# A change to a kernel

A Trainium2 kernel in raw Bass. Each change is traced through the code before it is run; then its result is given, and at the end why.

## The inputs

From the reference program:

~~~python
D_MODEL = 1024
BATCH = 1
SEQ = 256
DEPTH = 2
CTX_LEN = 256
GRID_W = 64
N_MIXERS = 2
FFN_DIM = 2816
N_FOURIER_GROUPS = 4
FOURIER_GROUP_DIM = D_MODEL // N_FOURIER_GROUPS
RET_HEADS = 4
RET_QK_DIM = D_MODEL // RET_HEADS
RET_V_DIM = 2 * D_MODEL // RET_HEADS
RET_QK_TOTAL = RET_HEADS * RET_QK_DIM
RET_V_TOTAL = RET_HEADS * RET_V_DIM
RET_IN_DIM = 2 * RET_QK_TOTAL + 2 * RET_V_TOTAL
RET_CHUNK = 128
ROPE_BASE = 10000.0
N_MOD = 9
NORM_EPS = 1e-6
N_FOURIER_LAYERS = (DEPTH + N_MIXERS - 1) // N_MIXERS
N_RET_LAYERS = DEPTH // N_MIXERS
D_FF = 2816
HG_DK = 128
HG_HEADS = D_MODEL // HG_DK
HG_DV = D_MODEL // HG_HEADS
HG_WK = HG_HEADS * HG_DK
HG_WV = HG_HEADS * HG_DV
HG_CHUNK = 64
ATT_PATTERNS = ((128, 1), (512, 4), (2048, 16))
ATT_GROUPS = 3
ATT_HEADS = 4
ATT_DH = 128
ATT_W = ATT_GROUPS * ATT_HEADS * ATT_DH
ATT_OUT = ATT_HEADS * ATT_DH
ROPE_THETA = 10000.0
EPS = 1e-6
P_IN = sum(SPLIT_SIZES)
_drawn_inputs = setup_inputs
def setup_inputs(seed=0):
    out = dict(first_inputs(seed))
    for name, value in second_inputs(seed + 1).items():
        if name != "x":
            out[name + "_2"] = value
    return out
def setup_inputs(seed=0):
    import zlib
    import numpy as np
    out = dict(_drawn_inputs(seed))
    spreads = {}
    factors = {'ada_b': 2.926,
     'norm_g': 4.055,
     'four_b': 8.0,
     'hgrn_lb_logits_2': 3.436,
     'attn_q_norm_2': 8.0,
     'attn_k_norm_2': 8.0}
    for name, (base, spread) in spreads.items():
        noise = np.random.default_rng([zlib.crc32(name.encode()), seed]).standard_normal(out[name].shape)
        drawn = base * np.exp(spread * noise) if base else spread * noise
        out[name] = __import__('jax').numpy.asarray(drawn.astype(out[name].dtype))
    for name, factor in factors.items():
        out[name] = (out[name] * factor).astype(out[name].dtype)
    return out
~~~

## The kernel

This version passes the check below. Parts that the changes do not touch are left out, as marked.

~~~python
from contextlib import ExitStack
import numpy as np
import concourse.bass as bass
from concourse import mybir
F32 = mybir.dt.float32
F32R = mybir.dt.float32r
I32 = mybir.dt.int32
ALU = mybir.AluOpType
ACT = mybir.ActivationFunctionType
AXX = mybir.AxisListType.X
ds = bass.ds
P = 128
D = 1024
DC = D // P
# ... lines 15 to 19 left out
SLOTS = 4
# ... lines 21 to 27 left out
GRID_W = 64
LEVELS = (1, 2, 4, 8, 16, 32, 64)
def constants():
# ... lines 31 to 34 left out
    row = np.repeat(np.arange(SEQ // GRID_W, dtype=np.float32), GRID_W)
    col = np.tile(np.arange(GRID_W, dtype=np.float32), SEQ // GRID_W)
    inv = (np.float32(10000.0) ** (-np.arange(64, dtype=np.float32) / np.float32(64))).astype(np.float32)
    a1 = np.concatenate([row[:, None] * inv, col[:, None] * inv], 1).T
# ... lines 39 to 54 left out
    return dict(dft=f(dft), rope1=f(rope1), rope2=f(rope2), dist=f(dist), amask=f(amask),
                hmask=np.ascontiguousarray(hmask), ident=f(np.eye(P)))
def build(nc, A, out, stop=None):
    const = {k: nc.inline_tensor(v, name=f"const_{k}") for k, v in constants().items()}
    const = {k: (v.ap() if hasattr(v, "ap") and callable(v.ap) else v) for k, v in const.items()}
    phases, order = {}, []
    def phase(name, units, ks, blocks):
        assert units % SLOTS == 0
        first = sum(p["rounds"] for p in phases.values())
        phases[name] = dict(name=name, first=first, rounds=units // SLOTS, ks=ks, blocks=blocks)
# ... lines 65 to 68 left out
    ADA_ROWS = {"a00": [(0, j) for j in range(2, 8)], "a01": [(0, 8)] + [(1, j) for j in range(5)],
                "a10": [(1, j) for j in range(5, NMOD)]}
    ROW_SLOT = (3, 13, 22, 31, 41, 50)
    ada_units, row_number = [], {}
    def ada_source(l, j, k):
        return A["ada_w"][l][k * P:(k + 1) * P, j * D:(j + 1) * D]
    def ffn_phases(tag, gate, up, down):
        c0 = 0
        for half, n in enumerate(HALVES):
# ... lines 78 to 82 left out
        for i, (l, j) in enumerate(ADA_ROWS.get(tag, [])):
            row_number[l, j] = len(row_number)
            for k in range(DC):
                ada_units.append((l, j, k, SLOTS * phases[f"{tag}gu0"]["first"] + ROW_SLOT[i] + k))
# ... lines 87 to 101 left out
    for l in range(DEPTH):
# ... lines 103 to 105 left out
        for n, units, c0 in (("hq", 8, 0), ("hf", 8, 8), ("att_qk", 24, 32), ("hi", 8, 16), ("att_v", 12, 56), ("hg", 8, 24)):
            phase(f"{n}{l}", units, DC, columns(w, 0, DC, c0))
# ... lines 108 to 112 left out
    steps = []
    count = dict(norm=0, ffn=0, t=0, hi=0, lo=0, sq=0, ss=0, src="x_in")
    def norm(T, gain, mod, mode):
        a = dict(n=count["norm"], src=count["src"], T=T, gain=gain, mod=mod, mode=mode, t0=count["t"],
                 hi0=count["hi"], lo0=count["lo"], streams=T // SEQ, sq0=count["sq"],
                 act_from=0 if count["src"] == "x_fin" else DC - 1)
        a["ss"] = count["ss"]
        count["sq"] += DC - a["act_from"]
        count["ss"] += a["act_from"] > 0
        if a["n"] == 0:
            steps.append(("first", a))
        steps.append(("norm", a))
        count["norm"] += 1
# ... lines 126 to 131 left out
    def ffn(tag, T, mod, nrm):
        steps.append(("ffn", dict(tag=tag, f=count["ffn"], T=T, mod=mod, norm=nrm)))
        count["ffn"] += 1
        count["src"] = tag + "dn1"
    def mixer_order():
        units = [(ph, it, s) for ph, n in (("hq", 2), ("hf", 2), ("att_qk", 6), ("hi", 2), ("att_v", 3), ("hg", 2),
                                           ("gates", 4), ("br_b", 2)) for it in range(n) for s in range(SLOTS)]
        side = [[] for _ in units]
# ... lines 140 to 152 left out
        for half in range(2):
            put(QK + 35 + half, "values", half)
# ... lines 155 to 170 left out
        for hh in range(AH):
            u = HG + 2 + 5 * hh
            for d, kind in ((0, "scores"), (0, "maxima"), (1, "probs"), (2, "scale"), (3, "turn_probs"), (4, "attend"),
                            (4, "attended")):
                put(u + d, kind, hh)
        for (ph, it, s), items in zip(units, side):
            yield "unit", ph, it, s
            yield from items
# ... lines 179 to 181 left out
    for l in range(DEPTH):
        T2 = 2 * SEQ if l == 0 else SEQ
        ffn(f"a{l}0", 2 * SEQ, (l, 2), norm(2 * SEQ, None, (l, 0), "split"))
        a = norm(2 * SEQ, None, (l, 1), "plain" if l == 0 else "split")
        steps.append(("fourier" if l == 0 else "retention", dict(norm=a)))
        count["src"] = "four" if l == 0 else "ret_out"
        ffn(f"a{l}1", T2, (l, 8), norm(T2, None, (l, 2), "split"))
    norm(SEQ, V_FIN, None, "x")
    count["src"] = "x_fin"
    for l in range(DEPTH):
        ffn(f"b{l}0", SEQ, None, norm(SEQ, V_N1 + DC * l, None, "split2"))
        steps.append(("mixer", dict(l=l, norm=norm(SEQ, V_NM + DC * l, None, "split2"))))
        count["src"] = f"wout{l}"
        ffn(f"b{l}1", SEQ, None, norm(SEQ, V_N2 + DC * l, None, "split2"))
    final_src = count["src"]
    if stop is not None:
        steps = steps[:stop]
        last = {"ffn": lambda a: a["tag"] + "dn1", "fourier": lambda a: "four",
                "retention": lambda a: "ret_out", "mixer": lambda a: f"wout{a['l']}"}
        ends = [last[k](a) for k, a in steps if k in last]
        for name in order[order.index(ends[-1]) + 1:]:
            del phases[name]
            order.remove(name)
        final_src = ends[-1]
    with ExitStack() as ctx:
        def sb(name, shape, dt=F32):
            return ctx.enter_context(nc.sbuf_tensor(name, shape, dt))
        def sem(name):
            return ctx.enter_context(nc.semaphore(name))
        KMAX = max(HALVES)
        raw = [sb(f"raw{s}", [P, KMAX, P]) for s in range(SLOTS)]
        ident = sb("ident", [P, P])
        ones = sb("ones", [P, P])
# ... lines 215 to 220 left out
        square = sb("square", [P, 512])
        sumsq = sb("sumsq", [P, 512])
# ... lines 223 to 229 left out
        mv = sb("mv", [P, 2, 2])
        rroot = sb("rroot", [P, 2])
        smax = sb("smax", [P, 2, 2])
        ssum = sb("ssum", [P, 2])
        base = -(-nc.sbuf_base // 64) * 64
        block_kib = 4 * SLOTS * KMAX * P // 1024
        whi_all, wlo_all = [nc.alloc_sbuf_tensor_at(n, [P, SLOTS, KMAX, P], F32R, offset=base + 1024 * block_kib * i)
                            for i, n in enumerate(("whi_all", "wlo_all"))]
        w_f32 = [nc.alloc_sbuf_tensor_at(f"w_f32_{i}", [P, SLOTS, KMAX, P], F32, offset=base + 1024 * block_kib * i)
                 for i in range(2)]
        whi = [whi_all[:, s, :, :] for s in range(SLOTS)]
        wlo = [wlo_all[:, s, :, :] for s in range(SLOTS)]
        base += 2 * 1024 * block_kib
        room = nc.sbuf_usable_end - base
        def at(name, shape, kib, dt=F32):
            size = 4 * int(np.prod(shape[1:]))
            assert kib * 1024 + size <= room, (name, kib, size, room)
            return nc.alloc_sbuf_tensor_at(name, shape, dt, offset=base + int(kib * 1024))
        x = at("x", [P, DC, 512], 0)
        xn_hi = at("xn_hi", [P, DC, 512], 16, F32R)
        xn_lo = at("xn_lo", [P, DC, 512], 32, F32R)
        h_hi = at("h_hi", [P, KMAX, 512], 48, F32R)
        h_lo = at("h_lo", [P, KMAX, 512], 72, F32R)
        t_full = at("t_full", [P, DC, 512], 48)
        rows = at("rows", [P, 3, P], 48)
# ... lines 255 to 260 stand in the diff
        four_a = at("four_a", [P, 4, 4, 512], 64)
        dft = at("dft", [P, 2, 768], 96)
        z_hi = at("z_hi", [P, 16, SEQ], 48, F32R)
        z_lo = at("z_lo", [P, 16, SEQ], 64, F32R)
        r_q = at("r_q", [P, 2, SEQ], 80)
        r_k = at("r_k", [P, 2, 512], 82)
        r_vf = at("r_vf", [P, 4, 512], 86)
        r_yn = at("r_yn", [P, 2, 512], 86)
        r_z = at("r_z", [P, 4, SEQ], 90)
        r_v = at("r_v", [P, 4, 512], 94)
        r_g = at("r_g", [P, 4, SEQ], 102)
        r_m = at("r_m", [P, 4, SEQ], 106)
        r_p = at("r_p", [P, 4, SEQ], 110)
        dist = at("dist", [P, SEQ], 114)
        rope1 = at("rope1", [P, 2, SEQ], 115)
        r_t = at("r_t", [P, 4, SEQ], 117)
        x2 = at("x2", [P, DC, SEQ], 0)
        xn2_hi = at("xn2_hi", [P, DC, SEQ], 8, F32R)
        xn2_lo = at("xn2_lo", [P, DC, SEQ], 16, F32R)
        h2_hi = at("h2_hi", [P, KMAX, SEQ], 24, F32R)
        h2_lo = at("h2_lo", [P, KMAX, SEQ], 36, F32R)
        t2_full = at("t2_full", [P, DC, SEQ], 24)
        sq_fin = at("sq_fin", [P, DC, SEQ], 32)
        g_q = at("g_q", [P, HH, SEQ], 24)
        g_pr = at("g_pr", [P, HH, SEQ], 32)
        g_k = at("g_k", [P, HH, SEQ], 40)
# ... lines 287 to 297 left out
        a_rr = [square[:, u * SEQ:(u + 1) * SEQ] for u in range(2)]
# ... lines 299 to 306 left out
        m_hi = at("m_hi", [P, DC, SEQ], 76, F32R)
        m_lo = at("m_lo", [P, DC, SEQ], 84, F32R)
        m_f = [at(f"m_f{p}", [P, SEQ], 92 + p) for p in range(2)]
        m_t = [at(f"m_t{p}", [P, SEQ], 94 + p) for p in range(2)]
        tok_out = at("tok_out", [P, 2, D], 24)
        a_v = [w[:, 0:AG, DC:KMAX, :] for w in w_f32]
        def g_v(t, half):
            return raw[2 * t + half][:, DC:KMAX, :]
        onehot = mod[:].rearrange("p l j k s -> p (l j k s)")[:, 0:2 * P - 1]
        bank = [ctx.enter_context(nc.psum_tensor(f"bank{i}", [P, 512], F32)) for i in range(8)]
        landed = [sem(f"landed{s}") for s in range(SLOTS)]
        hi_done = [sem(f"hi_done{s}") for s in range(SLOTS)]
        lo_done = [sem(f"lo_done{s}") for s in range(SLOTS)]
        mm_done = [sem(f"mm_done{s}") for s in range(SLOTS)]
        bank_free = [sem(f"bank_free{s}") for s in range(SLOTS)]
        h_rounded = [sem(f"h_rounded{p}") for p in range(2)]
        h_done = [sem(f"h_done{p}") for p in range(2)]
        in_sem = sem("in_sem")
        x_landed = sem("x_landed")
        lg_landed = sem("lg_landed")
        trig_landed = sem("trig_landed")
        first_landed = [sem(f"first_landed{i}") for i in range(2 * DC)]
        first_mm = sem("first_mm")
        first_c = sem("first_c")
        first_cols = sem("first_cols")
# ... lines 332 to 337 stand in the diff
        vec_ready = sem("vec_ready")
        silc = sem("silc")
        x_t = sem("x_t")
        x_in = sem("x_in")
        x_fin = sem("x_fin")
        ss_done = sem("ss_done")
        stat = sem("stat")
        sq_act = sem("sq_act")
        rooted = sem("rooted")
        rstd_done = sem("rstd_done")
        rstd_spread = sem("rstd_spread")
        t_done = sem("t_done")
        xhi = sem("xhi")
        xn = sem("xn")
        plain = sem("plain")
        links = {e: sem(f"link_{e}") for e in ("dve", "act", "pool")}
        f_a, f_ae, f_aed, f_b, f_hi, f_lo = [sem(f"four_{n}") for n in ("a", "a_sb", "a_sb_dve", "b", "hi", "lo")]
        rt = {k: sem(f"ret_{k}") for k in ("qk", "kctx", "vf", "vt", "v", "dm", "expo", "s", "p", "y", "var", "root",
                                           "yn", "yt", "z", "zlo")}
        att = {k: sem(f"att_{k}") for k in ("vf", "vt", "v", "sq", "ss", "rt", "rr", "sp", "tk", "rope", "s", "mx",
                                            "ex", "rs", "p", "pt", "pte", "o", "ohi", "olo")}
        hg = {k: sem(f"hg_{k}") for k in ("d", "mm", "cp", "x", "xe", "o", "oe", "sq", "ss", "rt", "rr", "sp",
                                          "hm", "of", "ohi", "olo", "mf", "mhi", "mlo", "zero")}
        onehot_ready = sem("onehot_ready")
        lb_d = sem("lb_d")
# ... lines 363 to 382 left out
        class Link:
# ... lines 384 to 389 left out
            def after(self, n=None):
                self.eng.wait_ge(self.s, self.n if n is None else n)
        def rounds(eng, name, body, unroll=False):
            ph = phases[name]
            n, first = ph["rounds"], ph["first"]
            if unroll or n <= 2:
                for it in range(n - 1):
                    body(it + first, ph["ks"], it)
            else:
                with eng.Fori(0, n - 1) as it:
                    body(it + first, ph["ks"], it)
            body(n - 1 + first, next_ks[name], n - 1)
        def ada_slots(name, lag):
            s0 = SLOTS * phases[name]["first"]
            s1 = s0 + SLOTS * phases[name]["rounds"]
            return {slot + lag: (m, l, j, k) for m, (l, j, k, slot) in enumerate(ada_units) if s0 <= slot + lag < s1}
        def row_ends(name):
            return {g: u for g, u in ada_slots(name, 2).items() if u[3] == DC - 1}
# ... lines 408 to 410 left out
        def _(sp):
            def row(dst_tile, dst_row, src):
# ... lines 413 to 416 left out
            sp.dma_start(ident[:], const["ident"]).then_inc(in_sem, 16)
            row(0, V_AB0, r1(A["ada_b"][0]))
            row(0, V_NG, A["norm_g"].rearrange("l j (r p) -> (l j r) p", p=P))
            row(0, V_C, r1(A["c"][0]))
            row(1, 0, r1(A["ada_b"][1]))
            row(1, V_CC - P, r1(A["c_ctx"]))
            row(1, V_FIN - P, r1(A["final_g"]))
            row(1, V_FB - P, r1(A["four_b"][0]))
            row(1, V_N1 - P, r2(A["ffn1_norm_2"]))
            row(1, V_NM - P, r2(A["mix_norm_2"]))
            row(2, 0, r2(A["ffn2_norm_2"]))
            row(2, V_LB - 2 * P, r2(A["hgrn_lb_logits_2"]))
            row(2, V_ON - 2 * P, r2(A["hgrn_out_norm_2"]))
            row(2, V_QN - 2 * P, A["attn_q_norm_2"].rearrange("l g p -> (l g) p"))
            row(2, V_KN - 2 * P, A["attn_k_norm_2"].rearrange("l g p -> (l g) p"))
# ... lines 432 to 438 left out
            def load(name):
                ph = phases[name]
                extra = ada_slots(name, 6)
                def iteration(it):
                    r = it + ph["first"]
                    for s in range(SLOTS):
# ... lines 445 to 447 left out
                        if extra and SLOTS * r + s in extra:
                            m, l, j, k = extra[SLOTS * r + s]
                            if m >= 2:
                                sp.wait_ge(ada_used[m % 2], m // 2)
                            else:
                                sp.wait_ge(first_cols, 1)
                            sp.dma_start(ada_w[m % 2][:], ada_source(l, j, k)).then_inc(ada_landed[m % 2], 16)
                if extra or ph["rounds"] == 1 or ph["first"] == 0:
                    for it in range(ph["rounds"]):
                        iteration(it)
                else:
                    with sp.Fori(0, ph["rounds"]) as it:
                        iteration(it)
            for name in order:
                load(name)
                if name == order[0]:
                    sp.dma_start(dft[:], const["dft"]).then_inc(trig_landed, 16)
                    sp.dma_start(rope1[:], const["rope1"]).then_inc(trig_landed, 16)
                    sp.dma_start(dist[:], const["dist"]).then_inc(trig_landed, 16)
            sp.wait_ge(out_ready, 4)
            sp.dma_start(out[0].rearrange("(t p) d -> p t d", p=P), tok_out[:]).then_inc(out_sem, 16)
            sp.wait_ge(out_sem, 16)
        @block.tensor
        def _(pe):
            def block_mm(s, k, ks, T, hi, lo):
                o = bank[s][:, 0:T]
                pe.matmul(o, whi[s][:, k, :], hi, start=(k == 0), stop=False)
                pe.matmul(o, whi[s][:, k, :], lo, start=False, stop=False)
                return pe.matmul(o, wlo[s][:, k, :], hi, start=False, stop=(k == ks - 1))
# ... lines 477 to 487 stand in the diff
                ks, start = ph["ks"], 0
                tokens = T if callable(T) else (lambda s: T)
                reduces = row_ends(name)
                def one(it, first=False):
                    r = it + ph["first"]
                    if first and across:
                        for k0, k1 in [(k, k + 1) for k in range(ks // 2)] + [(ks // 2, ks)]:
                            for s in range(SLOTS):
                                if k0 == 0:
                                    slot_ready(s, r)
                                for k in range(k0, k1):
                                    if s == 0:
                                        for w in ready(k):
                                            pe.wait_ge(*w)
                                    mm = block_mm(s, k, ks, tokens(s), *moving(s, k))
                                if k1 == ks:
                                    mm.then_inc(mm_done[s], 1)
                        return
                    for s in range(SLOTS):
# ... lines 507 to 520 stand in the diff
                    one(0, True)
                    start = 1
                if reduces or ph["rounds"] - start == 1:
                    for it in range(start, ph["rounds"]):
                        one(it)
                elif ph["rounds"] > start:
                    with pe.Fori(start, ph["rounds"]) as it:
                        one(it)
            def pair(hi, lo, T):
                return lambda s, k: (hi[:, k, 0:T], lo[:, k, 0:T])
            def normed(a):
                hi, lo = (xn2_hi, xn2_lo) if a["mode"] == "split2" else (xn_hi, xn_lo)
                return pair(hi, lo, a["T"]), (lambda k: [(xn, a["lo0"] + k + 1)])
            pe.wait_ge(in_sem, 16 * n_inputs)
            pe.transpose(bank[4][:, 0:P], rows[:, 0, :], ident[:])
            pe.transpose(bank[4][:, P:2 * P], rows[:, 1, :], ident[:])
            pe.transpose(bank[4][:, 2 * P:2 * P + VEC3], rows[0:VEC3, 2, :], ident[0:VEC3, 0:VEC3]).then_inc(vec_t, 1)
            pe.wait_ge(vec_ready, 1)
            pe.wait_ge(first_c, 1)
            def first_unit(j, k):
                pe.wait_ge(first_landed[DC * j + k], 16)
                for half in range(2):
                    mm = pe.matmul(bank[half][0:4, :], first_cs[:, j, k, :],
                                   ada_first[DC * j + k][:, half * 512:(half + 1) * 512],
                                   start=(j == 0 and k == 0), stop=(j == 1 and k == DC - 1))
                    if j == 1 and k == DC - 1:
# ... lines 547 to 550 left out
            for k in range(DC):
                if k >= 4:
                    pe.wait_ge(x_in, k - 3)
                for t in range(4):
                    mm = pe.transpose(bank[4 + k % 4][:, t * P:(t + 1) * P], tok_in[:, t, k * P:(k + 1) * P], ident[:])
                mm.then_inc(x_t, 1)
            def fill(n):
                for _ in range(n):
                    pe.matmul(bank[6][:, 0:P], ident[:], ident[:], start=True, stop=True)
            def root_sum(a):
# ... lines 561 to 563 left out
                if a["act_from"]:
                    pe.wait_ge(ss_done, a["ss"] + 1)
                pe.wait_ge(sq_act, a["sq0"] + DC - a["act_from"])
                parts = ([sumsq] if a["act_from"] else []) + [square_tile(a, k) for k in range(a["act_from"], DC)]
                for c in range(tiles):
                    for n, part in enumerate(parts):
                        mm = pe.matmul(bank[4][:, c:c + 1], part[:, c * P:(c + 1) * P], ones[:, 0:1], start=(n == 0),
                                       stop=(n == len(parts) - 1))
                mm.then_inc(stat, 1)
            def root_spread(a):
# ... lines 574 to 576 left out
                for c in range(a["T"] // P):
                    mm = pe.matmul(bank[7][:, c * P:(c + 1) * P], rstd[:, c:c + 1].to_broadcast([P, P]), ident[:],
# ... lines 579 to 582 left out
            def do_first(a):
# ... lines 584 to 588 left out
                for half in range(2):
                    pe.wait_ge(bank_free[half], 1)
                    for c in range(4 * half, 4 * half + 4):
                        mm = pe.transpose(bank[5][:, 4 * c:4 * c + 4], ada_rows[0:4, c * P:(c + 1) * P], ident[0:4, 0:4])
# ... lines 593 to 598 left out
            def do_ffn(a):
                hi, lo = (h2_hi, h2_lo) if a["mod"] is None else (h_hi, h_lo)
                moving, ready = normed(a["norm"])
                for half in range(2):
                    linear(f"{a['tag']}gu{half}", moving, a["T"], ready if half == 0 else None,
                           a["T"] == 2 * SEQ and a["norm"]["n"] > 0)
# ... lines 605 to 607 left out
            def do_fourier(a):
# ... lines 609 to 621 left out
                for j in range(16):
                    g, lc, st = j // 4, j // 2 % 2, j % 2
# ... lines 624 to 626 left out
                    for c in range(2):
                        for part in range(2):
                            mm = pe.matmul(bank[4 + j % 4][:, 0:SEQ],
                                           four_a[:, 2 * st + c, g, part * SEQ + lc * P:part * SEQ + (lc + 1) * P],
# ... lines 631 to 634 left out
            def do_retention(a):
                _, ready = normed(a["norm"])
                for h in range(RH):
# ... lines 638 to 643 left out
                    for t in range(4):
# ... lines 645 to 649 left out
                        for e in range(4):
                            mm = pe.transpose(bank[4 + t][:, e * P:(e + 1) * P], r_vf[:, e, t * P:(t + 1) * P], ident[:])
# ... lines 652 to 669 left out
                    for b in range(2):
                        for e in range(2):
                            for i in range(2):
                                mm = pe.transpose(bank[6 + b][:, e * SEQ + i * P:e * SEQ + (i + 1) * P],
                                                  r_yn[:, i, (2 * b + e) * P:(2 * b + e + 1) * P], ident[:])
# ... lines 675 to 677 left out
            def do_mixer(a):
                l = a["l"]
                moving, ready = normed(a["norm"])
# ... lines 681 to 704 left out
                def row_sum(row, last, b, sq, s_):
                    pe.matmul(bank[b][:, 0:SEQ], onehot[:, P - 1 - row:2 * P - 1 - row], sq, start=(row == 0),
                              stop=(row == last)).then_inc(s_, 1)
                def row_spread(row, b, e, rr):
                    return pe.matmul(bank[b][:, e * SEQ:(e + 1) * SEQ], ident[:, row:row + 1].to_broadcast([P, P]), rr,
                                     start=True, stop=True)
                def sum_(c):
# ... lines 712 to 716 left out
                    row_sum(c % 12, 11, 7, a_sq[c % SLOTS], att["ss"])
# ... lines 718 to 729 left out
                def turn(i):
# ... lines 731 to 735 left out
                    for t in range(2):
                        for s in range(SLOTS):
                            mm = pe.transpose(bank[6 + t][:, s * P:(s + 1) * P], vfm[:, s, t * P:(t + 1) * P], ident[:])
# ... lines 739 to 758 left out
                def turn_probs(hh):
# ... lines 760 to 765 left out
                    for i, src in enumerate(flat):
                        mm = pe.transpose(bank[4 + i // 4][:, (i % 4) * P:(i % 4 + 1) * P], src, ident[:])
# ... lines 768 to 804 left out
                def values(half):
                    if half == 0:
                        pe.wait_ge(hg["xe"], 4 * (l + 1))
                        pe.wait_ge(att["v"], 10 * l + 4)
                    for h in range(4 * half, 4 * half + 4):
                        j, o = h // 2, (h % 2) * SEQ
                        if half and h % 2 == 0:
                            pe.wait_ge(hg["oe"], 4 * l + j - 1)
                        pe.matmul(bank[4 + j % 2][:, o:o + SEQ], g_v(0, h // 4)[:, h % 4, :],
                                  g_a[j][:, h % 2, 0:2, :], start=True, stop=False)
                        mm = pe.matmul(bank[4 + j % 2][:, o + P:o + SEQ], g_v(1, h // 4)[:, h % 4, :],
                                       g_a[j][:, h % 2, 2, :], start=False, stop=True)
                        if h % 2:
                            mm.then_inc(hg["o"], 1)
                def hsum(_):
                    pe.wait_ge(hg["oe"], 4 * l + 4)
                    pe.wait_ge(att["v"], turns[0])
                    for h in range(HH):
                        row_sum(h, HH - 1, 7, g_pr[:, h, :], hg["ss"])
# ... lines 824 to 830 left out
                steps_ = dict(unit=unit, sum=sum_, spread=spread, turn=turn, scores=scores, turn_probs=turn_probs,
                              attend=attend, pairs=pairs, cross=cross, values=values, hsum=hsum, hspread=hspread)
                for kind, *args in mixer_order():
                    if kind in steps_:
                        steps_[kind](*args)
# ... lines 836 to 838 left out
            do = dict(first=do_first, norm=do_norm, ffn=do_ffn, fourier=do_fourier,
                      retention=do_retention, mixer=do_mixer)
            for kind, a in steps:
                do[kind](a)
# ... lines 843 to 845 left out
            for t in range(2):
                for k in range(DC):
                    mm = pe.transpose(bank[4 + 2 * t + k // 4][:, (k % 4) * P:(k % 4 + 1) * P],
                                      xo[:, k, t * P:(t + 1) * P], ident[:])
# ... lines 850 to 852 left out
        def _(act):
# ... lines 854 to 859 left out
            def stream(name, evacuate=None):
                def body(r, ahead, it):
# ... lines 862 to 866 left out
                rounds(act, name, body)
# ... lines 868 to 891 left out
            def do_norm(a):
# ... lines 893 to 897 left out
                for k in range(DC):
                    for st in range(a["streams"]):
                        n += 1
                        act.wait_ge(t_done, n)
                        c = slice(st * SEQ, (st + 1) * SEQ)
# ... lines 903 to 906 left out
                        shift = mod[:, l, 3 * j, k, st:st + 1]
# ... lines 908 to 915 left out
            def do_ffn(a):
                T = a["T"]
# ... lines 918 to 927 left out
            def do_fourier(a):
                take_dft(3)
                for j in range(16):
                    act.wait_ge(f_b, j + 1)
                    k, st = j // 2, j % 2
                    act.copy(xn_hi[:, k, st * SEQ:(st + 1) * SEQ], bank[4 + j % 4][:, 0:SEQ]).then_inc(f_hi, 1)
                stream("four")
            def do_retention(a):
                for h in range(RH):
# ... lines 937 to 948 left out
                    def values(it, s, r):
                        if h and s == 0:
                            act.wait_ge(rt["yt"], 2 * h)
                            act.wait_ge(rt["zlo"], h)
                        act.copy(r_vf[:, s, :], bank[s][:]).then_inc(rt["vf"], 1)
                        act.wait_ge(rt["vf"], 4 * h + s + 1)
                        act.nop().then_inc(bank_free[s], 1)
                    stream(f"ret_v{h}", values)
# ... lines 957 to 964 left out
            def do_mixer(a):
# ... lines 966 to 970 left out
                def take_qk(s, c, r):
                    if 24 * l + c >= SLOTS:
                        act.wait_ge(att["ss"], 24 * l + c - SLOTS + 1)
# ... lines 974 to 989 left out
                def unit(ph, it, s):
# ... lines 991 to 995 left out
                    split_hi(s, r + 1, p["ks"] if it + 1 < p["rounds"] else next_ks[p["name"]])
                def root_(u):
                    act.wait_ge(att["ss"], 24 * l + 12 * (u + 1))
# ... lines 999 to 1037 left out
                def hroot(_):
                    act.wait_ge(hg["ss"], HH * (l + 1))
# ... lines 1040 to 1045 left out
                for kind, *args in mixer_order():
                    if kind in steps_:
                        steps_[kind](*args)
                p = phases[f"br_a{l}"]
                for it in range(p["rounds"]):
                    r = p["first"] + it
                    for s in range(SLOTS):
                        act.wait_ge(mm_done[s], r + 1)
                        split_hi(s, r + 1, p["ks"] if it + 1 < p["rounds"] else next_ks[p["name"]])
                        k = SLOTS * it + s
                        act.wait_ge(hg["mf"], DC * l + k + 1)
                        act.copy(m_hi[:, k, :], m_f[k % 2][:]).then_inc(hg["mhi"], 1)
                stream(f"wout{l}")
            do = dict(first=do_first, norm=do_norm, ffn=do_ffn, fourier=do_fourier,
                      retention=do_retention, mixer=do_mixer)
            for kind, a in steps:
                do[kind](a)
        @block.vector
        def _(dve):
            link = Link(dve, links["dve"])
            tt, stt, tsc = dve.tensor_tensor, dve.scalar_tensor_tensor, dve.tensor_scalar
            def split_lo(s, r, ks):
                if ks is None:
                    return
                dve.wait_ge(hi_done[s], r + 1)
                tt(wlo[s][:, 0:ks, :], raw[s][:, 0:ks, :], whi[s][:, 0:ks, :].bitcast(F32),
                   ALU.subtract).then_inc(lo_done[s], 1)
            def ada_unit(m, l, j, k):
                w, b = ada_w[m % 2], m % 2
                dve.wait_ge(ada_landed[b], 16 * (m // 2 + 1))
                if k:
                    dve.wait_ge(ada_sum, m)
                    dve.wait_ge(ada_used[1 - b], (m - 1) // 2 + 1)
                    stt(ada_acc[0][:], w[:], sil_c[:, k, 0:1], ada_acc[0][:], ALU.mult, ALU.add).then_inc(ada_sum, 1)
                    i = stt(ada_acc[1][:], w[:], sil_c[:, k, 1:2], ada_acc[1][:], ALU.mult, ALU.add)
                else:
# ... lines 1082 to 1087 stand in the diff
                link(tt(row, cols, bias.unsqueeze(2).broadcast_to([P, DC, 2]), ALU.add))
                link.after()
                if j % 3 == 1:
                    g = vec[:, V_NG + (3 * l + j // 3) * DC:V_NG + (3 * l + j // 3 + 1) * DC]
                    link(stt(row, row, 1.0, g.unsqueeze(2).broadcast_to([P, DC, 2]), ALU.add, ALU.mult))
                if j in (2, 8):
                    link(tsc(row, row, 0.5, None, ALU.mult))
# ... lines 1095 to 1100 stand in the diff
                        if evacuate is not None:
                            evacuate(it, s, r)
                        split_lo(s, r + 1, ahead)
                        if ends and SLOTS * r + s in ends:
# ... lines 1105 to 1113 stand in the diff
                dve.nop().then_inc(bank_free[s], 1)
            link(dve.memset(first_cs[:], 0.0))
            link.after()
# ... lines 1117 to 1122 stand in the diff
            def lower_bounds():
                dve.wait_ge(vec_ready, 1)
                l0, l1 = vec[:, V_LB:V_LB + HH], vec[:, V_LB + HH:V_LB + 2 * HH]
                link(tt(lbt[:, 0, :], l0, l1, ALU.max))
                link.after()
                tt(lbt[:, 1, :], l0, lbt[:, 0, :], ALU.subtract)
                tt(lbt[:, 2, :], l1, lbt[:, 0, :], ALU.subtract).then_inc(lb_d, 1)
                dve.wait_ge(lb_exp, 1)
                link(tt(lbt[:, 3, :], lbt[:, 1, :], lbt[:, 2, :], ALU.add))
                link.after()
                link(dve.reciprocal(lbt[:, 0, :], lbt[:, 3, :]))
                link(dve.memset(lb[:, 0, :], 0.0))
                link.after()
                link(tt(lb[:, 1, :], lbt[:, 2, :], lbt[:, 0, :], ALU.mult))
                link.after()
                link(tsc(lb1[:], lb[:], -1.0, 1.0, ALU.mult, ALU.add))
                dve.wait_ge(lg_landed, 16)
                link(tsc(lgb[:, 0:2, :].rearrange("p a b -> p (a b)"), lg[:], -1.0, None, ALU.mult))
                link.after()
                link(tt(lg[:], lg[:], lgb[:, 0:2, :].rearrange("p a b -> p (a b)"), ALU.min))
                link.after()
                link(tsc(lgb[:, 0, :], lg[:, 4:8], -1.0, None, ALU.mult))
                for c in range(2):
                    link(tsc(lgb[:, 1 + c, :], lg[:, 0:4], float(SEQ - P * c), None, ALU.mult))
                    link(tsc(lgb[:, 3 + c, :], lg[:, 4:8], float(SEQ + P * c), None, ALU.mult))
                link.after()
# ... lines 1149 to 1159 left out
            def do_norm(a):
# ... lines 1161 to 1173 left out
                def low(k):
                    for st in range(a["streams"]):
                        c = slice(st * SEQ, (st + 1) * SEQ)
                        dve.wait_ge(xhi, a["hi0"] + a["streams"] * k + st + 1)
                        if a["mode"] == "split2":
                            i = tt(lo[:, k, c], t[:, k, c], hi[:, k, c].bitcast(F32), ALU.subtract)
                        else:
                            l, j = a["mod"]
                            i = stt(lo[:, k, c], t[:, k, c], mod[:, l, 3 * j, k, st:st + 1], hi[:, k, c].bitcast(F32),
                                    ALU.add, ALU.subtract)
                    i.then_inc(xn, 1)
                for k in range(DC):
                    for st in range(a["streams"]):
                        c = slice(st * SEQ, (st + 1) * SEQ)
                        if a["mod"] is None:
                            g = vec[:, a["gain"] + k:a["gain"] + k + 1]
                        else:
                            l, j = a["mod"]
                            g = mod[:, l, 3 * j + 1, k, st:st + 1]
# ... lines 1193 to 1199 left out
            def residual(xt, s, k, T, gate):
                for st in range(T // SEQ):
                    c = slice(st * SEQ, (st + 1) * SEQ)
                    g = gate(k, st)
                    i = stt(xt[:, k, c], bank[s][:, c], g, xt[:, k, c], ALU.mult, ALU.add)
                i.then_inc(bank_free[s], 1)
            def do_ffn(a):
                T = a["T"]
                for half in range(2):
# ... lines 1209 to 1216 left out
                    if a["mod"] is None:
                        xt, gate = x2, lambda k, st: 0.5
                    else:
                        l, j = a["mod"]
                        xt, gate = x, lambda k, st: mod[:, l, j, k, st:st + 1]
                    stream(f"{a['tag']}dn{half}", lambda it, s, r: residual(xt, s, SLOTS * it + s, T, gate), True)
            def do_fourier(a):
# ... lines 1224 to 1232 left out
                def add(it, s, r):
                    k = SLOTS * it + s
                    for st in range(2):
                        c = slice(st * SEQ, (st + 1) * SEQ)
                        link(tsc(t_full[:, k, c], bank[s][:, c], vec[:, V_FB + k:V_FB + k + 1], mod[:, 0, 5, k, st:st + 1],
                                 ALU.add, ALU.mult))
                    link.after()
                    tt(x[:, k, :], x[:, k, :], t_full[:, k, :], ALU.add).then_inc(bank_free[s], 1)
                stream("four", add, True)
            def do_retention(a):
                cos, sin = rope1[:, 0, :], rope1[:, 1, :]
                for h in range(RH):
                    if h:
                        dve.wait_ge(rt["y"], 2 * h)
                    for c in range(2):
                        tsc(r_m[:, c, :], dist[:], -float(P * c), 0.0, ALU.add, ALU.max)
                        i = tsc(r_p[:, c, :], dist[:], -float(P * c), 0.0, ALU.add, ALU.min)
                    i.then_inc(rt["dm"], 1)
                    def rope(it, s, r):
# ... lines 1252 to 1265 left out
                        tt(dst[:, 1, 0:SEQ], r_t[:, 2, :], r_t[:, 3, :], ALU.add).then_inc(rt["qk"], 1)
# ... lines 1267 to 1272 left out
                    link.after()
                    link(tt(r_m[:], r_m[:], r_p[:], ALU.add))
# ... lines 1275 to 1279 left out
                    link.after()
# ... lines 1281 to 1287 left out
                    link.after()
# ... lines 1289 to 1293 left out
                    link.after()
# ... lines 1295 to 1304 left out
                def add(it, s, r):
                    if s % 2:
                        dve.wait_ge(bank_free[s - 1], r + 2)
                    residual(x, s, 2 * it + s // 2, SEQ, lambda k, st: mod[:, 1, 5, k, 0:1])
                stream("ret_out", add, True)
            def do_mixer(a):
# ... lines 1311 to 1314 left out
                def unit(ph, it, s):
# ... lines 1316 to 1318 left out
                    if ph == "hf":
                        after_act(ph, it, s)
                        link(tsc(g_pr[:, k, :], g_pr[:, k, :], lb1[:, l, k:k + 1], lb[:, l, k:k + 1], ALU.mult, ALU.add))
# ... lines 1322 to 1324 left out
                    split_lo(s, r + 1, p["ks"] if it + 1 < p["rounds"] else next_ks[p["name"]])
# ... lines 1326 to 1329 left out
                def rope(i):
# ... lines 1331 to 1340 left out
                    turned = a_s[:, 0:512].rearrange("p (c t) -> p c t", c=2)
                    for lo_, hi_ in ((0, 64), (64, 128)):
                        other = slice(64 - lo_, 128 - lo_)
                        link(tt(turned[lo_:hi_], a_qk[other, 2 * i:2 * i + 2, :],
                                rope2[other, 1, :].unsqueeze(1).broadcast_to([64, 2, SEQ]), ALU.mult))
                    link.after()
                    link(tt(two, two, cos.broadcast_to([P, 2, SEQ]), ALU.mult))
                    link.after()
                    tt(two, two, turned, ALU.add).then_inc(att["rope"], 1)
                def maxima(hh):
# ... lines 1351 to 1355 left out
                    for i, (c0, c1, b) in enumerate(((0, 384, 4), (384, 896, 5), (896, 1152, 6))):
                        dve.wait_ge(att["s"], 3 * n + i + 1)
                        link(tt(a_s[:, c0:c1], bank[b][:, 0:c1 - c0], amask[:, c0:c1], ALU.add))
                    link.after()
                    dve.tensor_reduce(smax[:, 0, 0:1], a_s[:, 0:384], AXX, ALU.max)
                    link(dve.tensor_reduce(smax[:, 0, 1:2], a_s[:, 384:1152], AXX, ALU.max))
                    link.after()
# ... lines 1363 to 1370 left out
                def keys(_):
                    for s in range(SLOTS):
                        after_act("hq", 1, s)
                    link.after()
                    link(dve.memset(g_ps[:], 1.0))
                    link(tsc(g_k[:], g_pr[:], -1.0, 1.0, ALU.mult, ALU.add))
                    link.after()
# ... lines 1378 to 1381 left out
                def decay(lv):
# ... lines 1383 to 1389 left out
                    link.after()
# ... lines 1391 to 1395 left out
                def totals(lv):
# ... lines 1397 to 1408 left out
                    link.after()
# ... lines 1410 to 1445 left out
                for kind, *args in mixer_order():
                    if kind in steps_:
                        steps_[kind](*args)
                p = phases[f"br_a{l}"]
                for it in range(p["rounds"]):
                    r = p["first"] + it
                    for s in range(SLOTS):
# ... lines 1453 to 1456 left out
                        split_lo(s, r + 1, p["ks"] if it + 1 < p["rounds"] else next_ks[p["name"]])
                        dve.wait_ge(bank_free[s], r + 2)
                        tt(m_f[k % 2][:], m_t[k % 2][:], gates_b[:, k, :], ALU.add).then_inc(hg["mf"], 1)
# ... lines 1460 to 1462 left out
                stream(f"wout{l}", lambda it, s, r: residual(x2, s, SLOTS * it + s, SEQ, lambda k, st: 1.0), True)
            do = dict(first=do_first, norm=do_norm, ffn=do_ffn, fourier=do_fourier,
                      retention=do_retention, mixer=do_mixer)
            for kind, a in steps:
                do[kind](a)
# ... lines 1468 to 1472 left out
        def _(pool):
            link = Link(pool, links["pool"])
            tt = pool.tensor_tensor
            pool.memset(ones[:], 1.0)
# ... lines 1477 to 1479 left out
            def do_norm(a):
# ... lines 1481 to 1485 left out
                for k in range(a["act_from"]):
                    pool.wait_ge(*chunk_ready(a["src"], k))
                    if k:
                        link.after()
                        link(tt(square[:, 0:T], xt[:, k, 0:T], xt[:, k, 0:T], ALU.mult))
                        link.after()
                        i = tt(sumsq[:, 0:T], sumsq[:, 0:T], square[:, 0:T], ALU.add)
                    else:
                        i = tt(sumsq[:, 0:T], xt[:, k, 0:T], xt[:, k, 0:T], ALU.mult)
                    if k < a["act_from"] - 1:
                        link(i)
                i.then_inc(ss_done, 1)
            def do_ffn(a):
                T = a["T"]
# ... lines 1500 to 1505 left out
                for half in range(2):
                    ph = phases[f"{a['tag']}gu{half}"]
                    q0 = gu_rounds(a["f"], half)
                    with pool.Fori(0, ph["rounds"]) as it:
# ... lines 1510 to 1516 left out
            def do_retention(a):
                for h in range(RH):
# ... lines 1519 to 1521 left out
                    link.after()
                    tt(z_lo[:, c, :], r_z[:], z_hi[:, c, :].bitcast(F32), ALU.subtract).then_inc(rt["zlo"], 1)
            def do_mixer(a):
                l = a["l"]
                if l == 0:
                    link(pool.memset(onehot, 0.0))
                    link.after()
                    pool.memset(onehot[:, P - 1:P], 1.0).then_inc(onehot_ready, 1)
                pool.wait_ge(stat, a["norm"]["n"] + 1)
# ... lines 1531 to 1533 left out
            do = dict(norm=do_norm, ffn=do_ffn, retention=do_retention, mixer=do_mixer)
            for kind, a in steps:
                if kind in do:
                    do[kind](a)
# ... lines 1538 to 1541 left out
def program(nc, shapes, stop=None):
    A = {n: nc.dram_tensor(f"in_{n}", shapes[n], F32, kind="ExternalInput").ap() for n in _INS}
    out = nc.dram_tensor("out_x", (1, SEQ, D), F32, kind="ExternalOutput").ap()
# ... lines 1545 to 1553 left out
~~~

## The check

Each version is built for the chip and then run in the instruction-level simulator with its race detector on. The run must end, and the outputs must be finite and agree with the reference within bounds. A version can fail by a data race, a semaphore race, a deadlock, NaN or inf, wrong values, a read of memory that it has not written, or a refusal by the build. The simulator fills memory that was never written with NaN and refuses most reads of bytes that still belong to an earlier tile.

## Change 1, to the kernel above

~~~diff
--- before.py
+++ after.py
@@ -255,6 +255,9 @@
         ada_w = [at(f"ada_w{i}", [P, D], 102 + 4 * i) for i in range(2)]
         ada_rows = at("ada_rows", [P, D], 102)
         ada_acc = [at(f"ada_acc{st}", [P, D], (110, 117)[st]) for st in range(2)]
+        ada_group = at("ada_group", [P, 2, 32], 121)
+        group_sel = at("group_sel", [P, 7, 32], 121.5)
+        ada_turned = [square, sumsq]
         ada_first = [at(f"ada_first{i}", [P, D], kib) for i, kib in
                      enumerate((16, 20, 24, 28, 32, 36, 40, 44, 80, 84, 88, 92, 52, 56, 60, 96))]
         tok_in = at("tok_in", [P, 4, D], 64)
@@ -332,6 +335,8 @@
         ada_landed = [sem(f"ada_landed{i}") for i in range(2)]
         ada_used = [sem(f"ada_used{i}") for i in range(2)]
         ada_sum = sem("ada_sum")
+        ada_grouped = sem("ada_grouped")
+        sel_ready = sem("sel_ready")
         ada_cols = sem("ada_cols")
         tab_sem = sem("tab_sem")
         vec_t = sem("vec_t")
@@ -477,11 +482,12 @@
             def slot_ready(s, r):
                 pe.wait_ge(lo_done[s], r + 1)
                 pe.wait_ge(bank_free[s], r + 1)
-            def ada_reduce(c, last):
-                for st in range(2):
-                    mm = pe.matmul(bank[5][:, 2 * c + st:2 * c + st + 1], ada_acc[st][:, c * P:(c + 1) * P], ones[:, 0:1],
-                                   start=True, stop=True)
-                if last:
+            def ada_reduce(j):
+                mm = pe.matmul(bank[5][:, 0:2 * DC].rearrange("p (k s) -> p k s", s=2),
+                               group_sel[:, 3 - j:7 - j, :].rearrange("p a b -> p (a b)"),
+                               ada_group[:].rearrange("p s (k j) -> p k s j", j=4)[:, :, :, j],
+                               start=(j == 0), stop=(j == 3))
+                if j == 3:
                     mm.then_inc(ada_cols, 1)
             def linear(name, moving, T, ready=None, across=False):
                 ph = phases[name]
@@ -507,14 +513,14 @@
                         slot_ready(s, r)
                         row = reduces.get(SLOTS * r + s) if reduces else None
                         if row:
-                            pe.wait_ge(ada_sum, row[0] + 1)
-                            pe.wait_ge(ada_used[row[0] % 2], row[0] // 2 + 1)
+                            pe.wait_ge(sel_ready, 1)
+                            pe.wait_ge(ada_grouped, row_number[row[1:3]] + 1)
                         for k in range(ks):
                             if first and s == 0:
                                 for w in ready(k):
                                     pe.wait_ge(*w)
-                            if row and k < DC:
-                                ada_reduce(k, k == DC - 1)
+                            if row and 1 <= k < 5:
+                                ada_reduce(k - 1)
                             mm = block_mm(s, k, ks, tokens(s), *moving(s, k))
                         mm.then_inc(mm_done[s], 1)
                 if ready is not None:
@@ -1082,6 +1088,21 @@
                     tsc(ada_acc[0][:], w[:], sil_c[:, k, 0:1], None, ALU.mult).then_inc(ada_sum, 1)
                     i = tsc(ada_acc[1][:], w[:], sil_c[:, k, 1:2], None, ALU.mult)
                 i.then_inc(ada_used[b], 1)
+            def group_row(m):
+                dve.wait_ge(ada_sum, m + 1)
+                dve.wait_ge(ada_used[m % 2], m // 2 + 1)
+                for st in range(2):
+                    if st:
+                        link.after()
+                    for half in range(2):
+                        link(dve.transpose(ada_turned[half][:], ada_acc[st][:, half * 512:(half + 1) * 512]))
+                    for half in range(2):
+                        link.after(link.n - 1 if half == 0 else None)
+                        i = dve.tensor_reduce(ada_group[:, st, 16 * half:16 * half + 16],
+                                              ada_turned[half][:].rearrange("p (j c) -> p j c", c=32), AXX, ALU.add)
+                        if st == 0:
+                            link(i)
+                i.then_inc(ada_grouped, 1)
             def finish_row(l, j, cols):
                 row = mod[:, l, j]
                 bias = vec[:, (V_AB0, V_AB1)[l] + DC * j:(V_AB0, V_AB1)[l] + DC * (j + 1)]
@@ -1095,6 +1116,7 @@
                 link.after()
             def stream(name, evacuate=None, unroll=False):
                 units, ends = ada_slots(name, 0), row_ends(name)
+                groups = {g: u for g, u in ada_slots(name, 1).items() if u[3] == DC - 1}
                 def body(r, ahead, it):
                     for s in range(SLOTS):
                         dve.wait_ge(mm_done[s], r + 1)
@@ -1105,9 +1127,11 @@
                             _, l, j, _ = ends[SLOTS * r + s]
                             dve.wait_ge(ada_cols, row_number[l, j] + 1)
                             finish_row(l, j, bank[5][:, 0:2 * DC].rearrange("p (k s) -> p k s", s=2))
+                        if groups and SLOTS * r + s in groups:
+                            group_row(groups[SLOTS * r + s][0])
                         if units and SLOTS * r + s in units:
                             ada_unit(*units[SLOTS * r + s])
-                rounds(dve, name, body, unroll or bool(units) or bool(ends))
+                rounds(dve, name, body, unroll or bool(units) or bool(ends) or bool(groups))
             dve.wait_ge(vec_t, 1)
             dve.tensor_copy(vec[:, 0:2 * P + VEC3], bank[4][:, 0:2 * P + VEC3]).then_inc(vec_ready, 1)
             for s in (2, 3):
@@ -1117,6 +1141,10 @@
             dve.wait_ge(silc, 1)
             dve.tensor_copy(first_cs[:, 0, :, 0:2], sil_c[:])
             dve.tensor_copy(first_cs[:, 1, :, 2:4], sil_c[:]).then_inc(first_c, 1)
+            link(dve.memset(group_sel[:], 0.0))
+            link.after()
+            dve.tensor_reduce(group_sel[:, 3, :], ident[:].rearrange("p (q c) -> p c q", q=4), AXX,
+                              ALU.add).then_inc(sel_ready, 1)
             for k in range(DC):
                 dve.wait_ge(x_t, k + 1)
                 dve.tensor_copy(x[:, k, :], bank[4 + k % 4][:]).then_inc(x_in, 1)
~~~

### Trace

1. Hunks in order.
 - Tiles: `ada_group` [P,2,32] at 121 KiB, `group_sel` [P,7,32] at 121.5 KiB, and `ada_turned = [square, sumsq]`, an alias of two existing tiles.
 - Semaphores: `ada_grouped`, `sel_ready`.
 - PE: `ada_reduce(j)` makes four accumulating matmuls into bank[5] columns 0:16, replacing 16 single-column matmuls.
 - `linear`: the waits on `ada_sum` and `ada_used` give way to `sel_ready` and `ada_grouped`. The reduce runs at k = 1..4.
 - DVE: `group_row(m)` does 32x32 transposes of `ada_acc` into `square`/`sumsq` and reduces them into `ada_group`.
 - `stream`: `groups` at lag 1; the round loop is unrolled when groups exist.
 - Setup: memset and reduce build `group_sel`.

2. Space. `ada_acc[1]` and `r_t` end at 121 KiB. `ada_group` takes 256 bytes, to 121.25. `group_sel` takes 896 bytes, to 122.375. The `room` total cannot be formed, since several allocations are left out; growth over 121 KiB is 1.375 KiB. No printed `at` tile used while the ada rows run reaches past 121 KiB.

3. Is the arithmetic right? A blockwise transpose gives turned[32a+i, 32b+c] = acc[32a+c, 32b+i]. Reducing over c leaves, at partition 32a+i and column b, the sum over quadrant a for feature 32b+i. Over both halves b runs 0..31, and feature k*128 + 32j + i has b = 4k + j, matching `"p s (k j) -> p k s j"`. The slice `[:, :, :, j]` is [P,8,2], in the same order as bank[5]'s `(k s)`.

4. Selector. `group_sel[:, 3, :]` holds sum over q of ident[p, 32q+c], so 1 where p mod 32 = c. The slice 3-j:7-j puts index 3 at block j: j=0 gives 3:7, block 0; j=3 gives 0:4, block 3. Output partition 32j+c sums the four quadrants of group column 4k+j. The three other matmuls add zero there, and all their inputs are finite after the memset. The values agree with the old column sums up to rounding.

5. Accumulation group. `start=(j == 0)` writes 128 partitions x 16 columns, and the next three accumulate. The `block_mm` calls between them write bank[s], s = 0..3, so nothing clears bank[5]'s bits in between. The Trainium skill (PSUM) says `first_mm` clears only the bank containing the output, which closes this.

6. Operands. The transposes are SBUF to SBUF on DVE, with dimensions 128 and 512, multiples of 32. The reduces write SBUF. `ident` is read on DVE after `vec_t`, which PE signals only after `pe.wait_ge(in_sem, 16 * n_inputs)`. The memset is linked and awaited before the selector reduce. PE waits `sel_ready`.

7. Links in `group_row`. For st=0, half 0 waits link.n-1, the first transpose; its reduce is linked, and half 1 waits for everything. For st=1, `link.after()` covers both earlier reduces before the tiles are rewritten. The last increment sits on the half-1 reduce, and DVE is a strict FIFO; half 0's last reduce lies ahead of it. The removed PE waits on `ada_sum` and `ada_used` reappear at the top of `group_row`, and PE follows through `ada_grouped`.

8. Does the next row overwrite `ada_acc` too soon? Row starts are 3, 13, 22, 31, 41, 50. Unit k=7 is at start+7 and the group at start+8: 11, 21, 30, 39, 49, 58. Reduces are at 12, 22, 31, 40, 50, 59. At slot 31, for instance, `finish_row` waits `ada_cols` before the new row's unit starts, and the transposes were awaited at slot 30. `ada_group` is likewise rewritten only after the preceding `ada_cols` wait.

9. Who else uses `square` and `sumsq`? Pool's `do_norm` writes `square[:, 0:T]` and reads and writes `sumsq[:, 0:T]` for k in range(act_from), with act_from = 7 for any source but x_fin. PE's `root_sum` then reads `sumsq`. So the question is whether a `group_row` can fall while Pool is summing.

10. Slot layout of an ffn. `g_v` takes `DC:KMAX` and indexes it with h % 4, and `h_hi` spans 48 to 72 KiB, so KMAX = 12. With 22 blocks of FFN width the halves are 12 and 10. The phase lines are left out, but gate and up take 2n units and down takes 8: 24 + 8 + 20 + 8 = 60 slots in either order. dn1 is slots 52..59. ROW_SLOT's last reduce at 59 fits this exactly.

11. First groups, slot 11 in gu0 of a00. The squares of the preceding norm fed `root_sum`, whose result DVE needed for the normalized tokens, so those reads precede it. Slots 21, 30, 39 and 49 are before dn1, where no chunk of the next norm is ready.

12. Last group of a00: `ADA_ROWS["a00"]` has six rows, j = 2..7, so row 5 has units 50..57 and its group at 58. Slot 58 is dn1, round 1, s = 2, chunk k = 6. DVE's body there does `residual(...)`, whose last instruction increments `bank_free[2]`, then `split_lo`, then `group_row`.

13. Pool meanwhile runs the norm after a00 with count["src"] = "a00dn1". It does `pool.wait_ge(*chunk_ready(a["src"], k))` for each k. `chunk_ready` is left out, but its per-chunk argument and the residual's increment point to `bank_free[k % 4]`. Chunk 0 becomes ready after slot 52 and writes `sumsq`; chunks 1..5 follow. Chunk 6 is released by slot 58's residual, immediately before `group_row`. Pool then writes `square`, reads it, and updates `sumsq`.

14. Is there a line ordering the two? `group_row` waits `ada_sum`, `ada_used` and `link_dve`, all incremented by DVE. None comes from Pool or follows `ss_done`. Pool waits on nothing that `group_row` increments; the diff leaves Pool untouched. Hidden lines 1481-1485 predate `ada_grouped`. DVE writes all 512 columns of both tiles while Pool's running sum lives in `sumsq`. Even where timing separates the instructions, PE's later read of `sumsq` is unordered with the transposes and would see turned data.

15. a01 also has six rows and repeats this. a10 has four and ends at slot 40.

16. Forecast: arithmetic, selector and link chain hold. The borrowed `square`/`sumsq` collide with Pool's sum of squares at slot 58 of a00. The race detector should report this before the damaged norm can be compared, so a data race is met first.

Verdict before the run: it fails with a data race (chance of passing: 5 in 100).

### Result

The version failed with a data race.

~~~text
RaceCondition: Single-core race (core 0)
WRITE(square) without proper synchronization with prior op WRITE(square) which is Pool instruction #76, but this WRITE is only synchronized with Pool instructions through #64.
Prior Instruction I-29885 :  PL TensorTensor wait:S[link_pool]>=23 out=[dt.float32@square_set:[[512, 128], [1, 512]]] in=[dt.float32@x_53_set+3072:[[4096, 128], [1, 512]], dt.float32@x_53_set+3072:[[4096, 128], [1, 512]]] op=AluOpType.mult  update:S[link_pool]++1
Current Instruction I-25350 : DVE StreamTranspose wait:S[ada_used1]>=24 out=[dt.float32@square_set:[[512, 128], [1, 512]]] in=[dt.float32@ada_acc0_63_set:[[1024, 128], [1, 512]]]  update:S[link_dve]++1
~~~

## Trying a fix

Steps 9 and 12 to 14 already found it. `ada_used1>=24` gives m = 47, row 5 of a00; its StreamTranspose overwrites `square` unordered with Pool #76, whose multiply reads x at +3072, chunk 6. A repair can take scratch outside both `square` and `sumsq`; `ada_w[m % 2]` is spent and exactly 4 KiB, if its release waits for the reduces.

~~~diff
--- before.py
+++ after.py
@@ -258,5 +258,4 @@
         ada_group = at("ada_group", [P, 2, 32], 121)
         group_sel = at("group_sel", [P, 7, 32], 121.5)
-        ada_turned = [square, sumsq]
         ada_first = [at(f"ada_first{i}", [P, D], kib) for i, kib in
                      enumerate((16, 20, 24, 28, 32, 36, 40, 44, 80, 84, 88, 92, 52, 56, 60, 96))]
@@ -1088,20 +1087,26 @@
                     tsc(ada_acc[0][:], w[:], sil_c[:, k, 0:1], None, ALU.mult).then_inc(ada_sum, 1)
                     i = tsc(ada_acc[1][:], w[:], sil_c[:, k, 1:2], None, ALU.mult)
-                i.then_inc(ada_used[b], 1)
+                if k == DC - 1:
+                    link(i)
+                else:
+                    i.then_inc(ada_used[b], 1)
             def group_row(m):
                 dve.wait_ge(ada_sum, m + 1)
-                dve.wait_ge(ada_used[m % 2], m // 2 + 1)
+                link.after()
+                turned = [ada_w[m % 2][:, half * 512:(half + 1) * 512] for half in range(2)]
                 for st in range(2):
                     if st:
                         link.after()
                     for half in range(2):
-                        link(dve.transpose(ada_turned[half][:], ada_acc[st][:, half * 512:(half + 1) * 512]))
+                        link(dve.transpose(turned[half], ada_acc[st][:, half * 512:(half + 1) * 512]))
                     for half in range(2):
                         link.after(link.n - 1 if half == 0 else None)
                         i = dve.tensor_reduce(ada_group[:, st, 16 * half:16 * half + 16],
-                                              ada_turned[half][:].rearrange("p (j c) -> p j c", c=32), AXX, ALU.add)
+                                              turned[half].rearrange("p (j c) -> p j c", c=32), AXX, ALU.add)
                         if st == 0:
                             link(i)
                 i.then_inc(ada_grouped, 1)
+                dve.wait_ge(ada_grouped, (m + 1) // DC)
+                dve.nop().then_inc(ada_used[m % 2], 1)
             def finish_row(l, j, cols):
                 row = mod[:, l, j]
~~~

Pool's tiles are no longer touched, and no space is added. `ada_used` keeps one increment per unit, so SP cannot load unit m + 2 before the last reduce. The tightest such load is index 20, against group slot 11, whose body needs loads only to 15, so no cycle forms. The link wait covers unit m's second accumulate. Remaining risk: hidden lines that use these bytes or semaphores, and values the race concealed. Chance of passing: 85 in 100.

The patched version passed the check.

The version with the patch passed in the simulator and was not run on a chip. It cures the fault: the four transposes write a spent weight buffer, and its release follows the last reduce. It gives up loading unit m + 2 during the grouping. The forecast's "tightest such load is index 20" is false: group slot 21 meets index 29, eight slots on instead of nine. Making Pool wait `ada_grouped` before its sum was another possible place.

## Why change 1 failed

The rule comes from the code: `sumsq` holds Pool's running sum from chunk 0 until `root_sum` reads it, and `square` holds Pool's product in each of chunks 1 to 6, so another engine may write `sumsq` only outside that span, and `square` only outside the time from a product to its add, in both cases ordered with Pool by waits. Before the change, `ada_reduce` read `ada_acc` directly and DVE needed no scratch there.

A chip would be harmed (not run). Transposes after Pool's last add replace the sum, and transposes between Pool's chunk 0 write and that add destroy the partial sum. The Trainium skill (architecture overview) calls unsynced concurrent access a real hazard.

The trace in hindsight. Steps 9 to 14 decided it.

Step 14 is false in "PE's later read of `sumsq` is unordered with the transposes". The slot 59 reduce makes PE wait `ada_grouped`, which follows all four transposes, before it reaches the next norm. The read is ordered and can still see damaged data.

Step 13 rested on the left-out `chunk_ready`, step 10 on left-out phase lines for the 60 slots; the message gives no slot numbers but agrees with both, for it reports row 5's transpose as unordered with Pool's product of chunk 6. Step 15's repeat in a01 was not reached by the failing run. The patched version turns that row, like all the others, in `ada_w[m % 2]`.

To carry over. When a change borrows existing tiles as scratch, list the other engines' live spans on them, running accumulators included, and test every position at which the borrowing code runs, above all the last one, which may overlap the next step's early work.
